# A change to a kernel

A Trainium2 kernel in raw Bass. Each change is traced through the code before it is run; then its result is given, and at the end why.

## The inputs

From the reference program:

~~~python
D_MODEL = 1024
BATCH = 1
SEQ = 1024
DEPTH = 1
RET_HEADS = 4
RET_DK = 128
RET_DV = 256
RET_CHUNK = 128
RET_QK = RET_HEADS * RET_DK
RET_V = RET_HEADS * RET_DV
ROPE_BASE = 10000.0
CONV_WIDTH = 1024
CONV_K = 3
IN_SPLITS = (RET_QK, RET_QK, RET_V, RET_V, CONV_WIDTH, CONV_WIDTH, CONV_WIDTH, D_MODEL, D_MODEL)
IN_WIDTH = 2 * RET_QK + 2 * RET_V + 3 * CONV_WIDTH + 2 * D_MODEL
PEER_HEADS = 8
PEER_NKEYS = 128
PEER_NEXPERTS = PEER_NKEYS * PEER_NKEYS
PEER_QDIM = 256
PEER_HALF = PEER_QDIM // 2
PEER_TOPK = 16
PEER_TOK_BLOCK = 128
PLE_DIM = 256
EPS = 1e-6
kernel_name = "hybrid_retention_shortconv_peer_block"
_drawn_inputs = setup_inputs
def setup_inputs(seed: int = 0) -> dict:
    key = jax.random.key(seed)
    ks = jax.random.split(key, 24)
    f32 = jnp.float32
    nrm = lambda k, shape, scale: jax.random.normal(k, shape, f32) * scale
    return {
        "x": nrm(ks[0], (BATCH, SEQ, D_MODEL), 1.0),
        "p": nrm(ks[1], (DEPTH, BATCH, SEQ, PLE_DIM), 1.0),
        "g_mix": 1.0 + nrm(ks[2], (DEPTH, D_MODEL), 0.01),
        "w_in": nrm(ks[3], (DEPTH, D_MODEL, IN_WIDTH), D_MODEL ** -0.5),
        "conv_w": nrm(ks[4], (DEPTH, CONV_K, CONV_WIDTH), CONV_K ** -0.5),
        "conv_b": nrm(ks[5], (DEPTH, CONV_WIDTH), 0.01),
        "w_ret_up": nrm(ks[6], (DEPTH, RET_V, D_MODEL), RET_V ** -0.5),
        "w_conv_up": nrm(ks[7], (DEPTH, CONV_WIDTH, D_MODEL), CONV_WIDTH ** -0.5),
        "w_out": nrm(ks[8], (DEPTH, D_MODEL, D_MODEL), D_MODEL ** -0.5),
        "g_ffn": 1.0 + nrm(ks[9], (DEPTH, D_MODEL), 0.01),
        "w_peer_q": nrm(ks[10], (DEPTH, D_MODEL, PEER_HEADS * PEER_QDIM), D_MODEL ** -0.5),
        "peer_k1": nrm(ks[11], (DEPTH, PEER_HEADS, PEER_NKEYS, PEER_HALF), PEER_HALF ** -0.5),
        "peer_k2": nrm(ks[12], (DEPTH, PEER_HEADS, PEER_NKEYS, PEER_HALF), PEER_HALF ** -0.5),
        "peer_u": nrm(ks[13], (DEPTH, PEER_NEXPERTS, D_MODEL), D_MODEL ** -0.5),
        "peer_v": nrm(ks[14], (DEPTH, PEER_NEXPERTS, D_MODEL), 0.5),
        "g_ple": 1.0 + nrm(ks[15], (DEPTH, D_MODEL), 0.01),
        "w_ple_proj": nrm(ks[16], (DEPTH, PLE_DIM, D_MODEL), PLE_DIM ** -0.5),
        "w_ple_gate": nrm(ks[17], (DEPTH, D_MODEL, D_MODEL), D_MODEL ** -0.5),
        "g_final": 1.0 + nrm(ks[18], (D_MODEL,), 0.01),
    }
def setup_inputs(seed=0):
    import zlib
    import numpy as np
    out = dict(_drawn_inputs(seed))
    spreads = {}
    factors = {'conv_b': 3.753, 'g_ffn': 2.716, 'g_ple': 8.0, 'g_final': 5.812}
    for name, (base, spread) in spreads.items():
        noise = np.random.default_rng([zlib.crc32(name.encode()), seed]).standard_normal(out[name].shape)
        drawn = base * np.exp(spread * noise) if base else spread * noise
        out[name] = __import__('jax').numpy.asarray(drawn.astype(out[name].dtype))
    for name, factor in factors.items():
        out[name] = (out[name] * factor).astype(out[name].dtype)
    return out
~~~

## The kernel

This version passes the check below. Parts that the changes do not touch are left out, as marked.

~~~python
import collections
from contextlib import ExitStack
import numpy as np
import concourse.bass as bass
from concourse import mybir
F32 = mybir.dt.float32
F32R = mybir.dt.float32r
BF16 = mybir.dt.bfloat16
U32 = mybir.dt.uint32
ALU = mybir.AluOpType
ACT = mybir.ActivationFunctionType
AX_X = mybir.AxisListType.X
P = 128
D = 1024
T = 1024
DC = D // P
HALF = 512
HEADS, DK, DV = 4, 128, 256
CHUNK = 128
NCH = T // CHUNK
PH, NKEYS, TOPK = 8, 128, 16
TT = T // P
# ... lines 23 to 25 left out
NE = NKEYS
R_PAIR = 0
M1_PAIR = R_PAIR + 3 * HEADS
C_PAIR = M1_PAIR + DC
M2_PAIR = C_PAIR + 3 * DC // 2
O_PAIR = M2_PAIR + DC
Q_PAIR = O_PAIR + DC // 2
S1 = Q_PAIR + PH
# ... lines 34 to 37 left out
PAIRS = F_PAIR + DC // 2 - S1
# ... lines 39 to 42 left out
NS = 3
TS = NS * P
TDN = T - TS
ND = TT - NS
HD = TDN // 2
TB = 32
# ... lines 49 to 56 stand in the diff
START = (0, TS)
CHUNKS = (TS // CHUNK, TDN // CHUNK)
FULL = ((0, 0, HALF), (HALF, HALF, HALF))
PARTS = (((0, 0, TS),), ((0, 0, HD), (HALF, HD, HD)))
DENSE = PARTS[1]
PICKED_AT = 30
STAT_TURN = 2
TURN_AT = 22
NORM_TURN = 5
ACC = (0, 1, 0)
# ... lines 67 to 79 stand in the diff
        ring = RING if k < due(SHIFT_ROWS) else RING_END if k < A_DOTS else RING_B
        home = min(ring, key=lambda r: last.get(r, -1))
        homes.append(home)
# ... lines 83 to 88 left out
LAST_LOW = max(k for k in range(DOTS) if HOMES[k] < 3)
FIRST_HEAD = [("kT", 1), ("scores", 0), ("v0", 0), ("v1", 1), ("kv", 0)]
HEAD = [("o0", 0), ("o1", 1), ("mean", 0), ("kT", 1), ("scores", 0), ("var", 1), ("v0", 0), ("v1", 1), ("kv", 0)]
LAST = [("o0", 0), ("o1", 1), ("mean", 0), ("var", 1)]
class Scratch:
    def __init__(self, uses, filled, before):
        self.uses, self.filled0, self.before = uses, filled, before
    def at(self, name):
# ... lines 97 to 104 left out
    def drained(self, name):
        return self.free(name) + 1
# ... lines 107 to 116 left out
def query_scratch(h, ps):
    return Scratch([("s0", 1), ("s1", 1)], ps * FILLED_S1 + FILLED_R + 2 * h,
                   ((ps + 1) * SCRATCH_S1[0], ps * SCRATCH_S1[1] + SCRATCH_R[1] + 2 * h))
# ... lines 120 to 136 left out
def build(nc, x_t, p_t, stream, u_rows, v_rows, key_t, gains, conv_c, rope, head_c, shape_c, out_t,
          score_d, act_d, gate_d, res_d):
    with ExitStack() as ctx:
# ... lines 140 to 144 left out
        def region(start):
            at = [start]
# ... lines 147 to 161 left out
        iota = lay("iota", [P, P], F32)
# ... lines 163 to 225 left out
        s_top = lay("s_top", [P, NS, PH, TOPK], F32)
        lay = region(set2 + 48 * 1024)
        atok = [lay(f"atok{t}", [P, D], F32) for t in range(2)]
        s_ix = lay("s_ix", [P, NS, PH, 3 * TOPK], U32)
# ... lines 230 to 235 left out
        s_left = lay("s_left", [P, 2, NKEYS], F32)
        s_cand = lay("s_cand", [P, TOPK, TOPK], F32)
        s_candl = lay("s_candl", [P, TOPK * TOPK], F32)
        s_v16 = lay("s_v16", [P, 2, TOPK], F32)
        atok.append(nc.alloc_sbuf_tensor_at("atok2", [P, D], F32, offset=tmp0 + 4 * K4))
        lay = region(set1 + 40 * 1024)
        sc = lay("sc", [P, NS, 2 * PH, NKEYS], F32)
# ... lines 243 to 248 left out
        scores = lay("scores", [P, PH * 2, NKEYS], F32)
# ... lines 250 to 252 left out
        stage = lay("stage", [P, 2, TDN], F32)
# ... lines 254 to 256 left out
        eq = lay("eq", [P, PH * TOPK, TOPK], BF16)
        left = lay("left", [P, 2, NKEYS], F32)
        cand = lay("cand", [P, TOPK, TOPK], F32)
        candl = lay("candl", [P, TOPK * TOPK], F32)
        v16 = lay("v16", [P, 2, TOPK], F32)
        sel_ix = lay("sel_ix", [P, PH, 3 * TOPK], U32)
        sel_v = lay("sel_v", [P, PH, TOPK], F32)
        pos = [lay(f"pos{i}", [P, PH, TOPK], U32) for i in range(2)]
        picked = lay("picked", [P, 3, P], F32)
        gsum = lay("gsum", [P, PH], F32)
# ... lines 267 to 296 left out
        def res_row(c, ps):
            if ps == 2:
                return res[:, c, :]
            at = slice(START[ps], START[ps] + WIDTH[ps])
# ... lines 301 to 309 left out
        scr_drained = [sem("scr_drained0"), sem("scr_drained1")]
# ... lines 311 to 344 left out
        head_ranked = sem("head_ranked")
# ... lines 346 to 386 left out
        def _(sp):
# ... lines 388 to 435 left out
        def _(pool):
# ... lines 437 to 445 left out
            def odd_rows(norm, first, dst_lo, dst_hi, src):
                for c in range(1, DC, 2):
                    pool.wait_ge(row_hi, first + c + 1)
                    pool.tensor_tensor(dst_lo[:, c, :], src[:, c % 4, :], dst_hi[:, c, :].bitcast(F32),
                                       ALU.subtract).then_inc(norm_lo[1], 1)
            at_row = [0]
            def gather():
                k = at_row[0]
                at_row[0] += 1
                t, n = divmod(k % UDOTS, P)
                if k == 0:
                    pool.wait_ge(idx_ready, NS)
                    pool.wait_ge(atok_in, 2)
                if k == A_DOTS:
                    pool.wait_ge(tile_done, 2 * B_PAIR)
                    for q in act_st:
                        pool.wait_ge(q, 16 + 16 * (NE // 2))
                if BEFORE[k] is not None:
                    pool.wait_ge(dot_done, BEFORE[k] + 1)
                table = u_rows if k < UDOTS else v_rows
                pool.indirect_dma_start(rows[HOMES[k]][:, :], None, table[:, :],
                                        bass.IndirectOffsetOnAxis(ap=s_idx[:, t, n:n + 1], axis=0)) \
                    .then_inc(rows_in[HOMES[k]], 16)
# ... lines 469 to 482 left out
            for tile in range(2 * S1, 2 * B_PAIR):
                split(tile // 2, tile % 2, tile, False)
                if tile == 2 * (S1 + Q_PAIR) + 1:
                    odd_rows(3, 7 * DC, mix_lo[1], mix_hi[1], rowb[1])
                while at_row[0] < due(tile - 2 * S1):
                    gather()
            pool.wait_ge(tile_done, 2 * B_PAIR)
            for n in range(NE):
                pool.wait_ge(v_hi_made, n + 1)
# ... lines 492 to 500 stand in the diff
            pool.wait_ge(dot_done, DOTS)
            for s in range(2):
# ... lines 503 to 510 left out
        def _(pe):
# ... lines 512 to 529 left out
            def fill(m, name):
                pe.wait_ge(scr_drained[m.slot(name)], m.free(name))
# ... lines 532 to 537 left out
            def column_mean(m, name, ones, src, w):
                mean_into(fill(m, name), ones, src, w).then_inc(scr_filled, 1)
# ... lines 540 to 542 left out
            for q in (main_drained[0], main_drained[1], scr_drained[0], scr_drained[1]):
                pe.sem_inc(q, 1)
            pe.sem_inc(gates_drained, 2)
            pe.sem_inc(gates_filled, 2)
            pe.sem_inc(b_filled, 8)
            pe.sem_inc(b_drained, 2)
# ... lines 549 to 564 left out
            def head(h, ps, first=False):
                m = retention_scratch(h, ps)
                tile, use, heads = 2 * S1 * ps + 6 * h, S1 * ps + 3 * h, HEADS * ps + h
                at, hi, lo = PARTS[ps], a_hi[ps], a_lo[ps]
# ... lines 569 to 619 left out
            def mixers(ps):
                base, at = S1 * ps, PARTS[ps]
# ... lines 622 to 666 left out
            pe.wait_ge(main_drained[0], Q_PAIR + 1)
# ... lines 668 to 673 left out
            pe.wait_ge(atok_saved, NS)
# ... lines 675 to 691 left out
            def quarter(m, first=None):
                for w in range(2):
                    pe.wait_ge(oh_act, 2 * m + w + 1)
                    pe.wait_ge(gates_drained, 2 * m + w + 1)
                    if w == 0 and first is not None:
                        pe.wait_ge(sel_drained, first + 1)
                    for k in range(4):
                        last = pe.matmul(scr[1][:, w * HALF + k * P:w * HALF + (k + 1) * P],
                                         hot[:, 4 * w + k, P:2 * P], oh[:, 4 * w + k, :], start=True, stop=True)
                    last.then_inc(gates_filled, 1)
            def select(j):
                pe.wait_ge(picked_ready, j + 1)
                pe.wait_ge(gates_drained, 32 * j + 2)
                for k in range(3):
                    last = pe.transpose(scr[1][:, k * P:(k + 1) * P], picked[:, k, :], ident[:, :])
                last.then_inc(sel_filled, 1)
            def expert_tile(pair, s):
                tile_mm(2 * pair + s, pair, s, mix_hi[1], mix_lo[1], parts=DENSE)
            pe.wait_ge(scr_drained[1], query_scratch(PH - 1, 1).drained("s1"))
            with pe.Fori(0, LEAD // 2) as i:
                for s in range(2):
                    expert_tile(A_PAIR + i, s)
            with pe.Fori(0, ND) as j:
                for k in range(SPAN):
# ... lines 716 to 723 stand in the diff
            def group(b, u):
                for dt in range(DC):
                    slot = main[dt % 2]
                    pe.wait_ge(b_drained, DC * b + dt + 1)
                    for k in range(EG):
                        if dt == 0:
                            pe.wait_ge(v_split, EG * b + k + 1)
                            pe.wait_ge(h_ready, EG * b + k + 1)
                        for vt, ht in ((v_hi, h_hi), (v_hi, h_lo), (v_lo, h_hi)):
                            for half in range(2):
                                last = pe.matmul(slot[:, half * HALF:half * HALF + HD],
# ... lines 735 to 762 left out
            pe.wait_ge(b_drained, DC * NGRP + 2)
# ... lines 764 to 789 left out
        def _(act):
# ... lines 791 to 826 left out
            def head(h, ps, first=False, last=False):
                m = retention_scratch(h, ps)
                tile, heads, w = 2 * S1 * ps + 6 * h, HEADS * ps + h, WIDTH[ps]
# ... lines 830 to 928 left out
            def scores_in(h, s):
# ... lines 930 to 934 left out
                act.sem_inc(scr_drained[1], 1)
# ... lines 936 to 958 left out
            def tokens_up():
                m = retention_scratch(HEADS, 1)
                act.wait_ge(scr_drained[0], m.drained("mean"))
                act.wait_ge(scr_drained[1], m.drained("var"))
                act.copy(scr[1][:, :], atok[0][:, :]).then_inc(atok_in, 1)
                act.copy(scr[0][:, :], atok[1][:, :]).then_inc(atok_in, 1)
                for t in range(NS):
                    act.wait_ge(tops_ready, t + 1)
                    act.activation(s_top[:, t, :, :], s_top[:, t, :, :], ACT.Exp).then_inc(exp_done, 1)
            mixers(1, tokens_up)
            def scores_out(h, s):
# ... lines 970 to 975 stand in the diff
                              stage[:, s, :].rearrange("p (t n) -> p t n", t=ND)).then_inc(score_st[s], 16)
            query(0, 0, 1)
            query(0, 1, 1)
            scores_out(0, 0)
            with act.Fori(1, PH) as h:
# ... lines 981 to 984 left out
            scores_out(PH - 1, 1)
            def softmax(n, values):
                act.wait_ge(tops_ready, n + 1)
                act.activation(values[:, :, :], values[:, :, :], ACT.Exp).then_inc(exp_done, 1)
            def load_scores(j):
# ... lines 990 to 996 stand in the diff
                act.wait_ge(act_st[s], 16 * (e // 2) + 16)
                act.activation(actb[:, s, :].rearrange("p (a t) -> p a t", a=2),
# ... lines 999 to 1002 left out
            def weigh_hots(m):
                j, q = divmod(m, 16)
                for w in range(2):
                    act.wait_ge(hot_made, 2 * m + w + 1)
                    for k in range(4):
                        col = 8 * q + 4 * w + k
                        ins = act.activation(oh[:, 4 * w + k, :], hot[:, 4 * w + k, 0:P], ACT.Copy,
                                             scale=packed[j % 2][:, 2, col:col + 1])
                    ins.then_inc(oh_act, 1)
            def gates_out(m):
                block = m // 4
                buf = gbuf[block % 2]
                if m % 4 == 0:
                    act.wait_ge(gate_st[block % 2], 16 * (block // 2) + 16)
                for w in range(2):
                    at = 8 * (m % 4) + 4 * w
                    act.wait_ge(gates_filled, 2 * m + w + 3)
                    act.copy(buf[:, :, at:at + 4].rearrange("p e t -> p t e"),
                             scr[1][:, w * HALF:(w + 1) * HALF].rearrange("p (t e) -> p t e", t=4)) \
                        .then_inc(gates_drained, 1)
                if m % 4 == 3:
                    act.wait_ge(gates_drained, 2 * m + 4)
                    act.dma_start(gate_d[block].rearrange("p e t -> p (e t)"),
                                  buf[:, :, :].rearrange("p e t -> p (e t)")).then_inc(gate_st[block % 2], 16)
# ... lines 1027 to 1029 left out
            def load_act(b, k):
                u = b % 2
                act.dma_start(h32[u][:, k, :], act_d[EG * b + k]).then_inc(act_in[k], 16)
# ... lines 1033 to 1036 left out
            def v_cast(n):
                b, k = divmod(n, EG)
                act.wait_ge(raw_in[n % 2], 16 * (B_PAIR + n // 2) + 16)
                act.copy(v_hi[b % 2][:, k, :], raw[:, n % 2, :]).then_inc(v_hi_made, 1)
            def h_cast(b, k):
                act.wait_ge(h32_ready, EG * b + k + 1)
                act.copy(h_hi[b % 2][:, k, :], h32[b % 2][:, k, :]).then_inc(hhi_ready, 1)
            swap_at = min(m for m in range(16 * ND) if due(2 * S1 + tile_of(m) - 1) > 2 * P)
            for e in range(NE):
                if e == 0:
# ... lines 1047 to 1065 stand in the diff
                if e == LEAD + SPAN * ND + 4:
                    sparse_gelu(2)
                if e == NE - 5:
                    act.wait_ge(dot_done, LAST_LOW + 1)
                    for k in range(EG):
                        load_act(0, k)
                if e == NE - 4:
                    for i, q in enumerate(gate_st):
# ... lines 1074 to 1081 left out
            act.wait_ge(dot_done, A_DOTS)
            for k in range(EG):
                load_act(1, k)
            act.wait_ge(gates_drained, 32 * ND + 2)
# ... lines 1086 to 1105 left out
            act.wait_ge(dot_done, DOTS)
# ... lines 1107 to 1109 left out
            act.wait_ge(b_filled, DC * (NGRP - 1) + 8)
# ... lines 1111 to 1145 left out
        def _(dve):
# ... lines 1147 to 1155 left out
            def newton(ps, slot, rough, rough_done, drained, value):
                n0, n1, n2 = nt0[ps][:, :], nt1[ps][:, :], nt2[ps][:, :]
                dve.wait_ge(rough, rough_done - 1)
                dve.tensor_scalar(n1, slot[:, 0:(TS, TDN, T)[ps]], -0.5, -0.5 * EPS, ALU.mult, ALU.add) \
                    .then_inc(drained, 1)
                dve.wait_ge(rough, rough_done)
                steps.then(dve.tensor_tensor(n2, n0, n0, ALU.mult))
                dve.wait_ge(drained, value)
# ... lines 1164 to 1167 left out
            def norm_rows(norm, ps, first, which, dst_lo, dst_hi):
                def row(c):
# ... lines 1170 to 1173 left out
                    dve.scalar_tensor_tensor(rowb[ps][:, c % 4, :], res_row(c, ps), gain[:, which, c:c + 1],
                                             nt0[ps][:, :], ALU.mult, ALU.mult).then_inc(row_made, 1)
                row(0)
                row(1)
                for c in range(0, DC, 2):
                    if c + 2 < DC:
                        row(c + 2)
                    dve.wait_ge(row_hi, first + c + 1)
# ... lines 1182 to 1190 left out
            dve.sem_inc(ret_ready, 1)
            dve.sem_inc(merged_done, 1)
            dve.sem_inc(z_used, 1)
            dve.sem_inc(f_added, 2)
            for c in range(DC):
                add_square(0, c, 0)
            norm_rstd(0, 0, 0)
            dve.wait_ge(consts_in, 16 * 4)
# ... lines 1199 to 1246 stand in the diff
                steps.then(dve.tensor_tensor(values, values, sums[:, :].unsqueeze(2).to_broadcast([P, PH, TOPK]),
                                             ALU.subtract))
                dve.sem_inc(tops_ready, 1)
            def pick_places(ix, at):
                settled()
                places = ix[:, :, 2 * TOPK:3 * TOPK]
# ... lines 1253 to 1269 stand in the diff
            def pick_end(n, values, sums, dst):
                dve.wait_ge(exp_done, n + 1)
                settled()
                steps.then(dve.tensor_reduce(sums[:, :], values, AX_X, ALU.add))
                steps.then(dve.reciprocal(sums[:, :], sums[:, :]))
                steps.then(dve.tensor_tensor(dst.rearrange("p (h k) -> p h k", h=PH), values,
                                             sums[:, :].unsqueeze(2).to_broadcast([P, PH, TOPK]), ALU.mult))
            def pick_sparse(t):
                ix = s_ix[:, t, :, :]
                pick_places(ix, s_pos)
# ... lines 1280 to 1286 left out
                dve.sem_inc(idx_ready, 1)
            at_dot = [0]
            def dot(left_to_do=1):
                for _ in range(left_to_do):
                    k = at_dot[0]
                    at_dot[0] += 1
                    if k >= DOTS:
                        return
                    t, n = divmod(k % UDOTS, P)
                    got = rows[HOMES[k]]
                    if k < UDOTS:
                        acc = scr[(1, 0, 0)[t]]
                    else:
                        acc = scr[ACC[t]]
                    if k < UDOTS and n == 0:
                        dve.wait_ge(atok_in, (1, 2, 3)[t])
                    if k >= UDOTS and n == 0:
                        dve.wait_ge(s_ready, t + 1)
                        dve.wait_ge(dot_done, k)
                        if t == 1:
                            dve.wait_ge(gates_drained, 32 * ND + 2)
                        if t == 2:
                            dve.wait_ge(s_out, 1)
                    dve.wait_ge(rows_in[HOMES[k]], 16 * TURN[k])
                    if k < UDOTS:
                        dve.tensor_tensor_reduce(got[:, :], got[:, :], acc[:, :], 1.0, 0.0, ALU.mult, ALU.add,
                                                 s_dot[:, t, n:n + 1]).then_inc(dot_done, 1)
                    elif n == 0:
                        dve.tensor_scalar(acc[:, :], got[:, :], s_dot[:, t, 0:1], None, ALU.mult) \
                            .then_inc(dot_done, 1)
                    else:
                        dve.wait_ge(dot_done, k)
                        dve.scalar_tensor_tensor(acc[:, :], got[:, :], s_dot[:, t, n:n + 1], acc[:, :],
                                                 ALU.mult, ALU.add).then_inc(dot_done, 1)
            def dot_until(k):
                dot(max(0, k - at_dot[0]))
            def weigh_sparse(t):
                dve.wait_ge(s_gelu, t + 1)
                steps.then(dve.tensor_tensor(s_dot[:, t, :], s_dot[:, t, :], s_gate[:, t, :], ALU.mult))
                dve.sem_inc(s_ready, 1)
# ... lines 1327 to 1334 left out
            def lo_of(ps, first, dst_lo, dst_hi, cs=range(DC)):
                for c in cs:
                    dve.wait_ge(row_hi, 4 * DC * ps + first + c + 1)
                    dve.tensor_tensor(dst_lo[:, c, :], res_row(c, ps), dst_hi[:, c, :].bitcast(F32), ALU.subtract) \
                        .then_inc(row_lo, 1)
            def head(h, ps, first=False, last=False):
                m = retention_scratch(h, ps)
                heads, n_ch, w = HEADS * ps + h, CHUNKS[ps], WIDTH[ps]
                tile, use = 2 * S1 * ps + 6 * h, S1 * ps + 3 * h
                if not last:
                    for s, dst in ((0, kT[ps]), (1, qT[ps])):
                        dve.wait_ge(tile_done, tile + s + 1)
                        if s and not first:
                            dve.wait_ge(scr_filled, m.filled("o1"))
                        if not (first and s == 0):
                            dve.wait_ge(kq_ready, 2 * heads + s)
                        rotary(ps, dst, s)
                        settled()
# ... lines 1353 to 1359 stand in the diff
                    dve.tensor_tensor(nt2[ps][:, :], y[ps][:, 0, :], y[ps][:, 1, :], ALU.add).then_inc(ysum_ready, 1)
                    dve.wait_ge(scr_filled, m.filled("mean"))
                    for e in range(2):
                        dve.tensor_tensor(y[ps][:, e, :], y[ps][:, e, :], scr[0][:, 0:w], ALU.subtract) \
                            .then_inc(centered, 1)
                    dve.wait_ge(centered, 2 * heads)
                    dve.sem_inc(scr_drained[0], 1)
                if last:
                    lo_of(ps, DC, mix_lo[ps], mix_hi[ps], range(0, 1))
                if not last:
                    dve.wait_ge(scr_filled, m.filled("scores"))
                    dve.wait_ge(headc_in, 32 * heads + 32)
                    dve.tensor_tensor(sdec[ps][:, :, :], scr[0][:, 0:w].rearrange("p (n i) -> p n i", n=n_ch),
                                      headc[:, 0:CHUNK].unsqueeze(1).to_broadcast([P, n_ch, CHUNK]),
                                      ALU.mult).then_inc(scr_drained[0], 1)
                    q3 = qT[ps][:, :].rearrange("p (n i) -> p n i", n=n_ch)
                    dve.wait_ge(kq_ready, 2 * heads + 2)
                    dve.tensor_tensor(q3, q3, xi.unsqueeze(1).to_broadcast([P, n_ch, CHUNK]), ALU.mult) \
                        .then_inc(qxi_ready, 1)
                if not first:
                    dve.wait_ge(ysq_ready, 2 * heads)
# ... lines 1381 to 1384 left out
                    newton(ps, scr[1], gstd_done, 2 * heads, scr_drained[1], m.drained("var"))
                    for e in range(2):
                        steps.mark(dve.tensor_tensor(y[ps][:, e, :], y[ps][:, e, :], nt0[ps][:, :], ALU.mult))
                    settled()
                    for e in range(2):
# ... lines 1390 to 1396 stand in the diff
                        dve.tensor_tensor(alike(g[ps][:, e, :], ps), alike(g[ps][:, e, :], ps), cols(main[e], ps),
                                          ALU.mult).then_inc(main_drained[e], 1)
                    dve.wait_ge(scr_filled, m.filled("kv"))
                    for n in range(3 + ps):
# ... lines 1401 to 1405 left out
                        else:
                            ins = dve.scalar_tensor_tensor(dst, state[ps][:, n - 1, :] if n else held, headz[:, 1:2],
                                                           kv, ALU.mult, ALU.add)
                        if n == 2 + ps:
                            ins.then_inc(scr_drained[0], 1)
                            dve.wait_ge(scr_drained[0], m.drained("kv"))
                            dve.sem_inc(states_ready, 1)
# ... lines 1413 to 1419 stand in the diff
                head(0, ps, first=True)
                if ps == 0:
                    with dve.Fori(1, HEADS) as h:
# ... lines 1423 to 1431 left out
                def gated(n):
# ... lines 1433 to 1435 left out
                    dve.tensor_tensor(alike(res_row(n, ps), ps), cols(main[1], ps), alike(sg[ps][:, :], ps),
                                      ALU.mult).then_inc(main_drained[1], 1)
                    dve.wait_ge(main_drained[1], pair + 2)
                    dve.sem_inc(merged_done, 1)
                    spare(2 * (M1_PAIR + n) + 1)
                def conv(i):
                    for k in range(2):
                        tiles = [3 * k, 3 * k + 1, 3 * k + 2]
                        s_ch, s_cb = tiles[1] % 2, tiles[2] % 2
                        pairs = [base + C_PAIR + 3 * i + t // 2 for t in tiles]
# ... lines 1446 to 1452 left out
                        dve.wait_ge(main_drained[k], pairs[0] + 2)
                        dve.wait_ge(tile_done, 2 * pair_ch + s_ch + 1)
                        dve.tensor_tensor(alike(pb[:, 2:WIDTH[ps] + 2], ps), cols(main[s_ch], ps),
                                          alike(sg[ps][:, :], ps), ALU.mult).then_inc(main_drained[s_ch], 1)
                        dve.wait_ge(main_drained[s_ch], pair_ch + 2)
                        dve.sem_inc(merged_done, 1)
# ... lines 1459 to 1471 left out
                        dve.sem_inc(z_ready, 1)
# ... lines 1473 to 1476 left out
                def merge(n):
# ... lines 1478 to 1485 left out
                    dve.sem_inc(merged_done, 1)
                    if not isinstance(n, int) or n < DC - 1:
                        spare(2 * (M2_PAIR + n) + 1)
                def add_out(i):
                    norm = 1 + 2 * ps
                    for s in range(2):
                        r = res_row(2 * i + s, ps)
                        at = DC * norm + 2 * i + s
# ... lines 1494 to 1496 left out
                        dve.wait_ge(sq_done, at + 1)
                        dve.wait_ge(sq_added, at)
# ... lines 1499 to 1501 left out
                if ps == 0:
# ... lines 1503 to 1510 left out
                    with dve.Fori(0, DC - 1) as n:
                        inside = steps.enter(n, 1)
# ... lines 1513 to 1519 stand in the diff
                        gated(n)
                        if n < NS:
# ... lines 1522 to 1541 left out
                norm_rows(norm, ps, 4 * DC * ps + 3 * DC, 1, mix_lo[ps], mix_hi[ps])
            mixers(0, lambda tile: None)
            for c in range(DC):
# ... lines 1545 to 1555 stand in the diff
                dve.wait_ge(gates_filled, 2 * m + w + 1)
                dve.tensor_tensor(hot[:, 4 * w:4 * w + 4, 0:2 * P].rearrange("p t (a n) -> p a t n", a=2),
                                  iota[:, :].unsqueeze(1).unsqueeze(1).to_broadcast([P, 2, 4, NKEYS]),
                                  packed[j % 2][:, 0:2, cs].unsqueeze(3).to_broadcast([P, 2, 4, NKEYS]),
                                  ALU.is_equal).then_inc(hot_made, 1)
            def unpack(j):
                dve.wait_ge(sel_filled, j + 1)
                if j >= 2:
                    dve.wait_ge(oh_act, 32 * (j - 1))
                    dve.wait_ge(hot_made, 32 * (j - 1))
# ... lines 1566 to 1610 stand in the diff
                u = b % 2
                gates = gate_in if b else gate_first
                if k == 0:
# ... lines 1614 to 1616 left out
                dve.tensor_tensor(h3, h3, gates[:, :, k, :], ALU.mult).then_inc(h32_ready, 1)
            def lo_of_group(b, k):
                u = b % 2
                dve.wait_ge(hhi_ready, EG * b + k + 1)
# ... lines 1621 to 1633 left out
            for k in range(EG):
                weigh(0, k)
            for k in range(EG):
                lo_of_group(0, k)
            for b in range(NGRP - 1):
                for dt in range(DC):
                    drain(b, dt)
                    if dt < EG:
# ... lines 1642 to 1648 stand in the diff
            add_sparse(2)
            for c in range(2):
                dve.wait_ge(row_hi, 8 * DC + c + 1)
                dve.tensor_tensor(p_lo[:, c, :], p_raw[:, c, :], p_hi[:, c, :].bitcast(F32), ALU.subtract) \
                    .then_inc(row_lo, 1)
            for dt in range(DC):
                drain(NGRP - 1, dt)
# ... lines 1656 to 1674 left out
            for c in range(DC):
                dve.scalar_tensor_tensor(res[:, c, :], res[:, c, :], gain[:, 3, c:c + 1], nt0[2][:, :],
                                         ALU.mult, ALU.mult).then_inc(out_ready, 1)
# ... lines 1678 to 1680 left out
def shape_constants():
    f = np.float32
    half = DK // 2
# ... lines 1684 to 1689 left out
    pos = np.arange(CHUNK, dtype=f)
# ... lines 1691 to 1700 left out
def kernel(x, p, g_mix, w_in, conv_w, conv_b, w_ret_up, w_conv_up, w_out, g_ffn, w_peer_q, peer_k1,
# ... lines 1702 to 1707 left out
    at = np.cumsum([0, 4, 4, 8, 8, 8, 8, 8, 8, 8])
    q_, k_, v_, g_, cb, cc, ch, gr, gc = [w_in_t[at[i]:at[i + 1]] for i in range(9)]
    up_r, up_c, w_o = (weight_tiles(a(w)[0]) for w in (w_ret_up, w_conv_up, w_out))
    parts = []
# ... lines 1712 to 1749 left out
~~~

## The check

Each version is built for the chip and then run in the instruction-level simulator with its race detector on. The run must end, and the outputs must be finite and agree with the reference within bounds. A version can fail by a data race, a semaphore race, a deadlock, NaN or inf, wrong values, a read of memory that it has not written, or a refusal by the build. The simulator fills memory that was never written with NaN and refuses most reads of bytes that still belong to an earlier tile.

## Change 1, to the kernel above

~~~diff
--- before.py
+++ after.py
@@ -49,8 +49,9 @@
 NBLK = TDN // TB
 EG = 4
 NGRP = NE // EG
-LEAD = 16
-SPAN = 18
+LEAD = 4
+SPAN = 22
+QUARTERS = [1 + q * (SPAN - 1) // 16 for q in range(16)]
 UDOTS = NS * P
 DOTS = 2 * UDOTS
 WIDTH = (TS, TDN)
@@ -67,13 +68,18 @@
 LAST_ROWS = 2 * S1 + NE - 8
 SHIFT_ROWS = 2 * S1 + NE - 24
 def due(tile):
-    return max(0, 5 * (min(tile, LAST_ROWS) - PICKED_AT) // 2)
+    steady = 2 * S1 + LEAD + SPAN * (ND - 1)
+    tile = min(tile, LAST_ROWS)
+    return max(0, 5 * (min(tile, steady) - PICKED_AT) // 2 + 3 * max(0, tile - steady))
 A_DOTS = due(LAST_ROWS)
+B_DOTS = DOTS - A_DOTS
+def share(total, i, n):
+    return total * (i + 1) // n - total * i // n
 RING = tuple(range(8))
 RING_END = (3, 4, 5, 6, 7)
 RING_B = (3, 4, 5, 7, 8, 9, 10, 11, 12)
 def tile_of(m):
-    return LEAD + SPAN * (m // 16) + m % 16 + 1
+    return LEAD + SPAN * (m // 16) + QUARTERS[m % 16]
 def row_homes():
     homes, before, turn, last, used = [], [], [], {}, collections.Counter()
     for k in range(DOTS):
@@ -492,9 +498,8 @@
                 pool.tensor_tensor(v_lo[n // EG % 2][:, n % EG, :], raw[:, n % 2, :],
                                    v_hi[n // EG % 2][:, n % EG, :].bitcast(F32), ALU.subtract).then_inc(v_split, 1)
                 if n >= EG:
-                    for _ in range(3 if n % EG == EG - 1 else 2):
-                        if at_row[0] < DOTS:
-                            gather()
+                    for _ in range(share(B_DOTS, n - EG, NE - EG)):
+                        gather()
             while at_row[0] < DOTS:
                 gather()
             pool.wait_ge(h_ready, NE)
@@ -716,8 +721,8 @@
                     expert_tile(A_PAIR + LEAD // 2 + SPAN // 2 * j + k // 2, k % 2)
                     if k == 0:
                         select(j)
-                    elif k <= 16:
-                        quarter(16 * j + k - 1, first=j if k == 1 else None)
+                    elif k in QUARTERS:
+                        quarter(16 * j + QUARTERS.index(k), first=j if k == 1 else None)
             with pe.Fori(0, (NE - LEAD - SPAN * ND) // 2) as i:
                 for s in range(2):
                     expert_tile(A_PAIR + (LEAD + SPAN * ND) // 2 + i, s)
@@ -970,6 +975,8 @@
                 m = query_scratch(h, 1)
                 act.wait_ge(scr_filled, m.filled(f"s{s}"))
                 act.wait_ge(score_st[s], 16 * h + 16)
+                if s == 0 and not (isinstance(h, int) and h == 0):
+                    act.wait_ge(head_ranked, h)
                 act.copy(stage[:, s, :], scr[1][:, 0:TDN]).then_inc(scr_drained[1], 1)
                 act.wait_ge(scr_drained[1], m.drained(f"s{s}"))
                 act.dma_start(score_d[:, :, bass.ds(2 * h + s, 1), :].rearrange("t p a n -> p t (a n)"),
@@ -990,7 +997,7 @@
                 act.dma_start(scores[:, :, :], score_d[j].rearrange("p h n -> p h n")).then_inc(score_in, 16)
             for s in range(2):
                 act.wait_ge(score_st[s], 16 * PH + 16)
-            load_scores(0)
+            load_scores(1)
             def gelu(e):
                 s = e % 2
                 act.wait_ge(tile_done, 2 * A_PAIR + e + 1)
@@ -1047,19 +1054,19 @@
                     sparse_gelu(0)
                 gelu(e)
                 j, k = divmod(e - LEAD, SPAN)
-                if e == LEAD - 1:
+                if e == 1:
                     softmax(NS, sel_v)
-                    load_scores(1)
                 if 0 <= j < ND:
-                    if 1 <= k <= 16:
-                        gates_out(16 * j + k - 1)
-                    if k < 16:
-                        weigh_hots(16 * j + k)
-                        if 16 * j + k == swap_at:
+                    if k in QUARTERS:
+                        gates_out(16 * j + QUARTERS.index(k))
+                    if k + 1 in QUARTERS:
+                        q = QUARTERS.index(k + 1)
+                        weigh_hots(16 * j + q)
+                        if 16 * j + q == swap_at:
                             act.wait_ge(dot_done, 2 * P)
                             act.copy(scr[0][:, :], atok[2][:, :]).then_inc(atok_in, 1)
                             sparse_gelu(1)
-                    if k == SPAN - 1 and j + 1 < ND:
+                    if k == QUARTERS[15] and j + 1 < ND:
                         softmax(NS + j + 1, sel_v)
                         if j + 2 < ND:
                             load_scores(j + 2)
@@ -1199,48 +1206,53 @@
             norm_rows(0, 0, 0, 0, a_lo[0], a_hi[0])
             def settled():
                 dve.wait_ge(dve_step, steps.n)
-            def rank(src, v, rest, pairs, pairs_left, index, value, between=lambda: None):
+            def rank(src, v, rest, pairs, pairs_left, index, value):
                 settled()
                 for s in range(2):
                     steps.mark(dve.max(v[:, s, 0:8], src[s]))
-                between()
+                yield
                 settled()
                 for s in range(2):
                     steps.mark(dve.max_index(index(s, 0), v[:, s, 0:8], src[s]))
                     steps.mark(dve.match_replace(rest[:, s, :], v[:, s, 0:8], src[s], LOWEST))
+                yield
                 settled()
                 for s in range(2):
                     steps.mark(dve.max(v[:, s, 8:16], rest[:, s, :]))
-                between()
+                yield
                 settled()
                 for s in range(2):
                     steps.mark(dve.max_index(index(s, 8), v[:, s, 8:16], rest[:, s, :]))
                 steps.mark(dve.tensor_tensor(pairs[:, :, :], v[:, 0, :].unsqueeze(2).to_broadcast([P, TOPK, TOPK]),
                                              v[:, 1, :].unsqueeze(1).to_broadcast([P, TOPK, TOPK]), ALU.add))
                 flat = pairs[:, :, :].rearrange("p a b -> p (a b)")
+                yield
                 settled()
                 steps.mark(dve.max(value(0), flat))
-                between()
+                yield
                 settled()
                 steps.mark(dve.max_index(index(2, 0), value(0), flat))
                 steps.mark(dve.match_replace(pairs_left[:, :], value(0), flat, LOWEST))
+                yield
                 settled()
                 steps.mark(dve.max(value(8), pairs_left[:, :]))
-                between()
+                yield
                 settled()
                 steps.mark(dve.max_index(index(2, 8), value(8), pairs_left[:, :]))
             def rank_sparse(n):
                 h, t = divmod(n, NS)
                 dve.wait_ge(sc_in, 2 * h + 2)
-                rank((sc[:, t, 2 * h, :], sc[:, t, 2 * h + 1, :]), s_v16, s_left, s_cand, s_candl,
-                     lambda a, at: s_ix[:, t, h, a * TOPK + at:a * TOPK + at + 8],
-                     lambda at: s_top[:, t, h, at:at + 8])
-            ranked = [0]
+                return rank((sc[:, t, 2 * h, :], sc[:, t, 2 * h + 1, :]), s_v16, s_left, s_cand, s_candl,
+                            lambda a, at: s_ix[:, t, h, a * TOPK + at:a * TOPK + at + 8],
+                            lambda at: s_top[:, t, h, at:at + 8])
+            def sparse_parts():
+                for n in range(NS * PH):
+                    yield from rank_sparse(n)
+                    yield
+            parts = sparse_parts()
             def rank_some(n):
                 for _ in range(n):
-                    if ranked[0] < NS * PH:
-                        rank_sparse(ranked[0])
-                        ranked[0] += 1
+                    next(parts, None)
             def pick_begin(values, sums):
                 settled()
                 steps.then(dve.tensor_copy(sums[:, :], values[:, :, 0:1].rearrange("p h a -> p (h a)")))
@@ -1253,17 +1265,18 @@
                 steps.mark(dve.tensor_scalar(at[0][:, :, :], places, 4, None, ALU.logical_shift_right))
                 steps.mark(dve.tensor_scalar(at[1][:, :, :], places, TOPK - 1, None, ALU.bitwise_and))
             def pick_key(ix, at, same, dst, which, between=lambda: None):
-                same4 = same[:, :, :].rearrange("p (h k) a -> p h k a", h=PH)
+                heads = ix.shape[1]
+                same4 = same[:, :, :].rearrange("p (h k) a -> p h k a", h=heads)
                 settled()
                 steps.mark(dve.tensor_tensor(
                     same[:, :, :],
-                    at[which][:, :, :].rearrange("p h k -> p (h k)").unsqueeze(2).to_broadcast([P, PH * TOPK, TOPK]),
-                    iota[:, 0:TOPK].unsqueeze(1).to_broadcast([P, PH * TOPK, TOPK]), ALU.is_equal))
+                    at[which][:, :, :].rearrange("p h k -> p (h k)").unsqueeze(2).to_broadcast([P, heads * TOPK, TOPK]),
+                    iota[:, 0:TOPK].unsqueeze(1).to_broadcast([P, heads * TOPK, TOPK]), ALU.is_equal))
                 between()
                 settled()
                 steps.mark(dve.tensor_tensor(
                     same4, same4,
-                    ix[:, :, which * TOPK:(which + 1) * TOPK].unsqueeze(2).to_broadcast([P, PH, TOPK, TOPK]), ALU.mult))
+                    ix[:, :, which * TOPK:(which + 1) * TOPK].unsqueeze(2).to_broadcast([P, heads, TOPK, TOPK]), ALU.mult))
                 between()
                 settled()
                 steps.mark(dve.tensor_reduce(dst[:, which, :], same[:, :, :], AX_X, ALU.add))
@@ -1353,7 +1366,7 @@
                         dve.wait_ge(main_drained[s], use + 2)
                         rotary_end(ps, dst)
                         if ps and s == 0:
-                            rank_some(1)
+                            rank_some(8)
                 if not first:
                     for e in range(2):
                         dve.wait_ge(scr_drained[e], m.drained(f"o{e}"))
@@ -1390,7 +1403,7 @@
                         dve.tensor_tensor(res_row(2 * (h - 1) + e, ps), y[ps][:, e, :], g[ps][:, e, :], ALU.mult) \
                             .then_inc(ret_ready, 1)
                 if ps and not last:
-                    rank_some(2)
+                    rank_some(16)
                 if not last:
                     for e in range(2):
                         dve.wait_ge(sig_ready, 2 * heads + e + 1)
@@ -1413,7 +1426,7 @@
                         else:
                             steps.then(ins)
                     if ps:
-                        rank_some(2)
+                        rank_some(16)
             def mixers(ps, spare):
                 base = S1 * ps
                 dve.wait_ge(rope_in[ps], 32)
@@ -1513,7 +1526,7 @@
                         merge(n)
                         steps.leave(inside, DC - 1)
                 else:
-                    rank_some(NS * PH)
+                    rank_some(8 * NS * PH)
                     for t in range(NS):
                         pick_begin(s_top[:, t, :, :], s_gsum)
                     for n in range(DC):
@@ -1545,11 +1558,23 @@
                 add_square(2, c, 1)
             norm_rstd(2, 1, 0)
             norm_rows(2, 1, 4 * DC, 0, a_lo[1], a_hi[1])
-            rank_some(6)
+            rank_some(48)
             mixers(1, lambda tile: dot_until(due(tile)))
+            def rank_first(h):
+                m = query_scratch(h, 1)
+                dve.wait_ge(scr_drained[1], m.drained("s1"))
+                for part, _ in enumerate(rank((stage[:, 0, 0:P], stage[:, 1, 0:P]), v16, left, cand, candl,
+                                              lambda a, at: sel_ix[:, h, a * TOPK + at:a * TOPK + at + 8],
+                                              lambda at: sel_v[:, h, at:at + 8])):
+                    if part == 2:
+                        settled()
+                        dve.sem_inc(head_ranked, 1)
             for tile in range(2 * Q_PAIR, 2 * S1):
                 dve.wait_ge(tile_done, 2 * S1 + tile)
                 dot_until(due(tile - 1))
+                h, odd = divmod(tile - 2 * Q_PAIR - 3, 2)
+                if h >= 0 and not odd:
+                    rank_first(h)
             def hots(m, w):
                 j, q = divmod(m, 16)
                 cs = slice(8 * q + 4 * w, 8 * q + 4 * w + 4)
@@ -1566,45 +1591,53 @@
                 steps.then(dve.tensor_copy(packed[j % 2][:, :, :].rearrange("p a t -> p (a t)"), scr[1][:, 0:3 * P]))
                 dve.sem_inc(sel_drained, 1)
             def rank_dense(j, h):
-                rank((scores[:, 2 * h, :], scores[:, 2 * h + 1, :]), v16, left, cand, candl,
-                     lambda a, at: sel_ix[:, h, a * TOPK + at:a * TOPK + at + 8],
-                     lambda at: sel_v[:, h, at:at + 8])
-            def pick(n):
-                ix, values = sel_ix[:, :, :], sel_v[:, :, :]
-                pick_begin(values, gsum)
-                pick_places(ix, pos)
-                pick_key(ix, pos, eq, picked, 0)
-                pick_key(ix, pos, eq, picked, 1)
-                pick_end(n, values, gsum, picked[:, 2, :])
+                return rank((scores[:, 2 * h, :], scores[:, 2 * h + 1, :]), v16, left, cand, candl,
+                            lambda a, at: sel_ix[:, h, a * TOPK + at:a * TOPK + at + 8],
+                            lambda at: sel_v[:, h, at:at + 8])
+            def pick_keys(half):
+                hs = slice(PH // 2 * half, PH // 2 * (half + 1))
+                ks = slice(P // 2 * half, P // 2 * (half + 1))
+                pick_places(sel_ix[:, hs, :], [at[:, hs, :] for at in pos])
+                for which in range(2):
+                    pick_key(sel_ix[:, hs, :], [at[:, hs, :] for at in pos], eq[:, ks, :], picked[:, :, ks], which)
+            def pick_rest(n):
+                pick_end(n, sel_v[:, :, :], gsum, picked[:, 2, :])
                 settled()
                 dve.sem_inc(picked_ready, 1)
             dve.wait_ge(tile_done, 2 * A_PAIR)
             for q in res_st:
                 dve.wait_ge(q, 16)
             weigh_sparse(0)
-            for j in range(ND + 1):
-                if j < ND:
+            rank_first(PH - 1)
+            pick_begin(sel_v[:, :, :], gsum)
+            pick_keys(0)
+            pick_keys(1)
+            pick_rest(NS)
+            for j in range(ND):
+                if j + 1 < ND:
                     dve.wait_ge(score_in, 16 * j + 16)
                 for h in range(PH):
-                    if j:
-                        if h == 0:
-                            unpack(j - 1)
-                        m = 16 * (j - 1) + 2 * h
-                        for w in range(2):
-                            hots(m, w)
-                        dot_until(due(2 * S1 + tile_of(m) - 1))
-                    elif h:
-                        dot_until(due(2 * S1 + 2 * h - 2))
-                    if j < ND:
-                        rank_dense(j, h)
-                    if j:
-                        for w in range(2):
-                            hots(m + 1, w)
-                        dot_until(due(2 * S1 + tile_of(m + 1) - 1))
-                if j == 3:
+                    if h == 0:
+                        unpack(j)
+                    m = 16 * j + 2 * h
+                    for w in range(2):
+                        hots(m, w)
+                    dot_until(due(2 * S1 + tile_of(m) - 1))
+                    if j + 1 < ND:
+                        for _ in rank_dense(j + 1, h):
+                            pass
+                        if h == PH // 2:
+                            pick_keys(0)
+                        if h == PH - 1:
+                            pick_begin(sel_v[:, :, :], gsum)
+                    for w in range(2):
+                        hots(m + 1, w)
+                    dot_until(due(2 * S1 + tile_of(m + 1) - 1))
+                if j == 2:
                     weigh_sparse(1)
-                if j < ND:
-                    pick(NS + j)
+                if j + 1 < ND:
+                    pick_keys(1)
+                    pick_rest(NS + j + 1)
             dot(A_DOTS - at_dot[0])
             weigh_sparse(2)
             def weigh(b, k):
@@ -1642,7 +1675,7 @@
                         weigh(b + 1, dt)
                     else:
                         lo_of_group(b + 1, dt - EG)
-                    dot(2 if dt == DC - 1 else 1)
+                    dot(share(share(B_DOTS, b, NGRP - 1), dt, DC))
                 if b in (TURN_AT + 1, TURN_AT + 3):
                     add_sparse((b - TURN_AT) // 2)
             dot(DOTS - at_dot[0])
~~~

### Trace

1. Hunks in order.
 - Constants: `LEAD` 16 to 4, `SPAN` 18 to 22, new `QUARTERS`.
 - `due` gets a second slope; `B_DOTS` and `share` are new; `tile_of` follows `QUARTERS`.
 - Pool, last phase: gathers are shared out by `share`.
 - PE: `quarter` runs at k in `QUARTERS`; `select(j)` stays at k = 0.
 - ACT `scores_out`: waits `head_ranked` before overwriting `stage[:, 0]`. The first `load_scores` is now block 1.
 - ACT expert loop: softmax at e = 1, and gates and hots follow `QUARTERS`.
 - DVE: `rank` becomes a generator, and the `rank_some` counts are multiplied by 8.
 - DVE `pick_key`: works on a number of heads taken from `ix`.
 - DVE: `rank_first(h)` ranks dense block 0 from `stage` during the query tiles.
 - DVE: the j loop has ND trips instead of ND + 1. The old first trip, with its `dot_until(due(2 * S1 + 2 * h - 2))`, is gone.
 - DVE, last phase: dots are shared out by `share`.

2. Numbers. R_PAIR 0, M1 12, C 20, M2 32, O 40, Q_PAIR 44, S1 = 52, so 2*S1 = 104. ND = 5, NE = 128. `QUARTERS` = 1,2,3,4,6,7,8,10,11,12,14,15,16,18,19,20: sixteen distinct values, all below 22. LEAD + SPAN*ND = 114, leaving 14 tiles, an even count; LEAD/2 = 2 and SPAN/2 = 11 are whole. `steady` = 104 + 4 + 88 = 196. A_DOTS = due(224) = 415 + 84 = 499, B_DOTS = 269. The shares telescope to 269 on both engines. Sound.

3. Is `stage` overwritten while `rank_first` reads it? `stage[:, s]` is last read as `src` by `max_index` and `match_replace`, issued before the second yield (part 1). At part 2 the code calls `settled()` and then `dve.sem_inc(head_ranked, 1)`, so those reads have completed. ACT waits `head_ranked >= h` before the s = 0 copy of head h, and the s = 1 copy comes later in the same ACT program. The data is present because DVE waits `scr_drained[1]` at `drained("s1")`. Closed by `act.wait_ge(head_ranked, h)`.

4. Which heads are ranked? For tile 91 to 103, `divmod(tile - 91, 2)` gives h = 0..6 at even offsets, and `rank_first(PH - 1)` covers 7. rank_first(0) comes after query tiles 0..2 of pass 1. ACT's `scores_out(0, 1)` needs no rank, and `scores_out(1, 0)` needs one rank that DVE gives without a later tile. No cycle is visible here; lines 981 to 984 are left out.

5. Swap of `scr[0]`. due(x) > 256 first at x = 133, so tile_of(m) >= 30: j = 1, 26 + 4 = 30, m = 19. At m = 18, due(132) = 255. At m = 19 DVE makes the hots first, then runs dot 255, then dot 256, which waits `atok_in >= 3`. ACT's `weigh_hots(19)` needs only those hots, then `dot_done >= 256`. This closes.

6. Pool gathers against DVE dots. Pool runs `split(tile // 2, tile % 2, tile, False)` and then `while at_row[0] < due(tile - 2 * S1): gather()`. With rel = tile - 104, expert tile e is rel 104 + e. A gather carries `pool.wait_ge(dot_done, BEFORE[k] + 1)`. For k < due(208) = 451 the homes come from `RING = tuple(range(8))` by least recent use, so at most eight rows may be gathered and not yet dotted. The bookkeeping lines are left out, but eight homes bound the count in any case. Does DVE keep within eight rows of what PE needs?

7. Test on the old code. During old j = 0, DVE reached due(2*S1 + 12) = due(116) = 5*86//2 = 215 dots. It then waited in `unpack(0)` for `select(0)`, which follows expert tile 16, rel 120. Pool must first finish gathers to due(119) = 222. Gather 221 needs dot_done >= 214, and 215 is there. The old schedule fits, with one dot to spare.

8. A middle boundary in the new code, j-1 to j. DVE's last dots reach rel 104 + LEAD + 22(j-1) + 19. `select(j)` follows tile LEAD + 22j, so pool must gather to the due of rel 104 + LEAD + 22j - 1, two tiles later. That is 5 rows at slope 2.5, and fewer than 8. Even j = 4 starts at `steady`, rel 196, so the steeper slope does not apply before it. Closed.

9. The first boundary in the new code. The query loop ends at tile = 103 with `dot_until(due(tile - 1))`: due(102) = 5*72//2 = 180 dots. DVE then runs, in order:
 - the waits on `tile_done` and `res_st`;
 - `weigh_sparse(0)` and `rank_first(PH - 1)`;
 - `pick_begin`, `pick_keys(0)`, `pick_keys(1)` and `pick_rest(NS)`;
 - j = 0, h = 0: `unpack(0)`, which begins `dve.wait_ge(sel_filled, j + 1)`.
 None of these calls `dot`; `between` defaults to doing nothing. So dot_done stays at 180 until `sel_filled` reaches 1.

10. Who gives `sel_filled`? Only PE's `select(0)`, printed after `expert_tile(A_PAIR + LEAD // 2 + ...)` for k = 0, which is expert tile 4, rel 108. That tile uses the low half that pool's `split` of rel 108 makes. In pool program order that split comes after all gathers below due(107) = 5*77//2 = 192. Rows 180..191 are twelve rows not yet dotted, against eight homes.

11. The exact stop. At rel 105, due = 187: gather 186 needs dot_done >= 179, met. At rel 106, due = 5*76//2 = 190: gather 187 needs 180, met; gather 188 has BEFORE = 180 and needs dot_done >= 181. Pool stops there, with expert tile 2 split and tile 3 not. PE stops at expert tile 3 and never reaches `select(0)`; DVE waits for `sel_filled`; dot 180 comes only after that wait. The cycle is pool on DVE, DVE on PE, PE on pool.

12. Could some piece break it? `tile_mm` and the body of `split` are left out, so the wait of PE on the split low half is not printed. Without such a wait every weight tile would race, and `mix_lo[1]` is only the activation's low half. An early increment of `sel_filled` is not in the printed list of start-up increments, and with one `unpack(0)` would not wait for its own transposes. `tile_done >= 2*A_PAIR` needs only tiles before expert tile 0, so DVE does get to `unpack(0)`. ACT's softmax at e = 1 is reachable, since tiles 0 to 2 finish, so `pick_end` completes too. Nothing else adds to `dot_done`.

13. Remaining places. `pick_key` with `heads` = 4: eq[:, ks] has 64 rows = 4*16, and dst `picked[:, :, ks]` indexed by `which` has 64 columns. Shapes agree. `load_scores(1)` then `load_scores(2)` under `score_in` 16j + 16 for block j + 1 gives the right counts. `sparse_gelu(2)` at e = 118 needs 384 dots, and due passes 384 earlier. No second fault.

14. Weighing. The cycle of step 11 depends only on counts, 180 dots done and a ninth undotted row asked for, so it holds on every schedule and comes before any output. The removed j = 0 dots are what kept the old schedule within eight rows. The forecast is a hang early in the expert tiles; the doubt left is in the bodies of `split` and `tile_mm`.

Verdict before the run: it deadlocks (chance of passing: 4 in 100).

### Result

The version deadlocked.

~~~text
DeadlockException: Deadlock detected!
simulate(): machine quiescent with 6 timeline(s) still parked — deadlock:
  Core 0: PL waits for DVE, DVE waits for PE, PE waits for PL.
  The program has branches, so an instruction said to be still to come may never run.
  Core 0: PL is stuck at I-1899 (RegisterMove, just before kernel.py:472): dot_done (Sem192) is 180 and must be >= 181. DVE I-23905 (ISA, kernel.py:1325) would add 1, but comes 5 instructions after I-19426, where DVE is stuck; 587 more instructions would add to it.
  Core 0: DVE is stuck at I-19426 (TensorCopy, kernel.py:1591): sel_filled (Sem169) is 0 and must be >= 1. PE I-9489 (Matmult, kernel.py:711) would add 1, but comes 107 instructions after I-9363, where PE is stuck.
  Core 0: PE is stuck at I-9363 (EventSemaphore, just before kernel.py:529): tile_split (Sem103) is 211 and must be >= 212. PL I-1910 (TensorTensor, kernel.py:450) would add 1, but comes 6 instructions after I-1899, where PL is stuck; 130 more instructions would add to it.
  Core 0: ACT is stuck at I-14082 (EventSemaphore, just before kernel.py:1005): tile_done (Sem104) is 211 and must be >= 212. PE I-9359 (Matmult, kernel.py:529) adds 1 on each pass of its loop, and PE is stuck in that loop at I-9363; 29 more instructions would add to it.
  Core 0: SP is stuck at I-23521 (FusedRegOps, just before kernel.py:395): tile_split (Sem103) is 211 and must be >= 212. PL I-1910 (TensorTensor, kernel.py:450) would add 1, but comes 6 instructions after I-1899, where PL is stuck; 130 more instructions would add to it.
~~~

## Trying a fix

Steps 9 to 11 found this fault. PL's 180 against 181 on `dot_done` is gather 188; DVE holds `sel_filled` at 0, PE `tile_split` at 211 against 212. `select(0)` needs at least 184 dots, so dots must precede `unpack(0)`, after the `exp_done` wait in `pick_rest(NS)`.

~~~diff
--- before.py
+++ after.py
@@ -1614,4 +1614,5 @@
             pick_keys(1)
             pick_rest(NS)
+            dot_until(due(2 * S1 + LEAD - 1))
             for j in range(ND):
                 if j + 1 < ND:
~~~

The new line runs dots 180 to 191, since due(107) is 192. Rows 180 to 187 are already issued; each dot frees a home, and rows 188 to 191 need splits no later than expert tile 3. Gather 191 needs 184 dots, so tile 4 and `select(0)` follow. ACT's softmax at e = 1 is then past. The risk is what the stop hid: later boundaries, the five homes of `RING_END` and the left-out `s_out` wait. Chance of passing: 80 in 100.

The patched version passed the check.

The patched version passed the check, so the added dots cure the fault; it was not run on a chip. In the stop, DVE only waits for `sel_filled`; PE, stopped before `select(0)`, is what leaves it at 0. Twelve dots now precede `unpack(0)` where four would reach the 184 needed, and the change's own lines all stay. Dots 180 to 187 could also stand between the picks, since pool issues their rows with only 180 dots done; the place after the `exp_done` wait was a choice, not a need. The pass shows no stop at `RING_END` or `s_out`; DVE's `s_out` wait is printed in `dot`, and the lines that raise `s_out` are left out. No hunk was tested alone.

## Why change 1 failed

The deciding rule comes from the code's own waits: DVE may wait for a PE result only when it has dotted every row whose home pool must reuse before splitting the tiles ahead of that result.

The earlier kernel had the same ring and the same `unpack` wait, but its first j trip dotted up to due(116) = 215. Pool had to gather 222 rows there, and the last of them needs only 214 dots.

On a chip the same semaphore waits could not be satisfied, which the Trainium skill's page on debugging hangs names as a usual cause; not run there.

The trace in hindsight. The forecast was right. Steps 9 to 11 decided it. Recounted: due(105) = 187, due(106) = 190, due(107) = 192, A_DOTS = 499, steady = 196, m = 19 for the swap. The result settles step 12's doubt: PE does wait on `tile_split`, and nothing raises `sel_filled` early. It also agrees with step 6's eight homes, since the wait shown asked for exactly 181, the count that step 11 gave for gather 188; that step and step 12 rested on left-out lines. The trace named no second fault, and the patched version agrees with its closures in steps 3, 5 and 13. It bears out step 8 as well: no dots were added before the later `unpack(j)`, and the run passed those boundaries with the 5 rows that the step counted against eight homes.

To carry over. When a change shortens the lead-in, or moves or removes work that also consumed ring rows, recount at each cross-engine wait how many rows the producer must fetch before that wait can be met, and compare the unconsumed rows with the number of homes.
